# A change to a kernel

A Trainium2 kernel in Tile for eight cores. Each change is traced through the code before it is run; then its result is given, and at the end why.

## The inputs

From the reference program:

~~~python
D_MODEL = 1024
BATCH = 1
SEQ = 256
DEPTH = 1
C_CONV = D_MODEL
K_CONV = 31
HEAD_DIM = 64
N_HEADS = D_MODEL // HEAD_DIM
N_KV_HEADS = N_HEADS // 8
GROUP = N_HEADS // N_KV_HEADS
WINDOW = 128
Q_BLOCK = 128
N_EXPERTS = 32
TOP_K = 4
D_FF = D_MODEL
SWIGLU_LIMIT = 7.0
SWIGLU_ALPHA = 1.702
MOE_BLOCK = 128
EPS = 1e-5
N_GLU = 2 * C_CONV
N_Q = N_HEADS * HEAD_DIM
N_KV = N_KV_HEADS * HEAD_DIM
N_GATE = 2 * D_MODEL
N_IN = N_GLU + N_Q + 2 * N_KV + N_GATE
kernel_name = "hybrid_conformer_swa_sink_alibi_moe"
_drawn_inputs = setup_float32
def setup_float32(seed: int = 0) -> dict:
    key = jax.random.key(0)
    ks = jax.random.split(key, 26)
    f = jnp.float32
    nrm = lambda k, shape, s: jax.random.normal(k, shape, f) * s
    D, F, E = D_MODEL, D_FF, N_EXPERTS
    return {
        "x": nrm(ks[0], (BATCH, SEQ, D), 1.0),
        "g_mix": 1.0 + nrm(ks[1], (D,), 0.05),
        "w_in": nrm(ks[2], (D, N_IN), D ** -0.5),
        "b_in": nrm(ks[3], (N_IN,), 0.02),
        "conv_w": nrm(ks[4], (K_CONV, C_CONV), K_CONV ** -0.5),
        "conv_b": nrm(ks[5], (C_CONV,), 0.02),
        "conv_ln_g": 1.0 + nrm(ks[6], (C_CONV,), 0.05),
        "conv_ln_b": nrm(ks[7], (C_CONV,), 0.02),
        "w_conv_out": nrm(ks[8], (C_CONV, D), C_CONV ** -0.5),
        "b_conv_out": nrm(ks[9], (D,), 0.02),
        "attn_sinks": nrm(ks[10], (N_HEADS,), 0.5),
        "w_attn_out": nrm(ks[11], (N_Q, D), N_Q ** -0.5),
        "b_attn_out": nrm(ks[12], (D,), 0.02),
        "w_out": nrm(ks[13], (D, D), D ** -0.5),
        "g_ffn": 1.0 + nrm(ks[14], (D,), 0.05),
        "w_router": nrm(ks[15], (D, E), D ** -0.5),
        "b_router": nrm(ks[16], (E,), 0.01),
        "w_gate": nrm(ks[17], (E, D, F), D ** -0.5),
        "b_gate": nrm(ks[18], (E, F), 0.02),
        "w_up": nrm(ks[19], (E, D, F), D ** -0.5),
        "b_up": nrm(ks[20], (E, F), 0.02),
        "w_down": nrm(ks[21], (E, F, D), F ** -0.5),
        "b_down": nrm(ks[22], (E, D), 0.02),
        "g_final": 1.0 + nrm(ks[23], (D,), 0.05),
    }
def setup_float32(seed=0):
    import zlib
    import numpy as np
    out = dict(_drawn_inputs(seed))
    spreads = {}
    factors = {'conv_ln_b': 3.074, 'b_gate': 6.501, 'b_up': 8.0, 'b_down': 6.139}
    for name, (base, spread) in spreads.items():
        noise = np.random.default_rng([zlib.crc32(name.encode()), seed]).standard_normal(out[name].shape)
        drawn = base * np.exp(spread * noise) if base else spread * noise
        out[name] = __import__('jax').numpy.asarray(drawn.astype(out[name].dtype))
    for name, factor in factors.items():
        out[name] = (out[name] * factor).astype(out[name].dtype)
    return out
def setup_inputs():
    return {k: jnp.asarray(v).astype(jnp.bfloat16) for k, v in setup_float32(0).items()}
~~~

## The kernel

This version passes the check below.

~~~python
from contextlib import ExitStack
from concourse import mybir
import concourse.bass as bass
import numpy as np
BF = mybir.dt.bfloat16
F32 = mybir.dt.float32
ALU = mybir.AluOpType
ACT = mybir.ActivationFunctionType
AX = mybir.AxisListType
ENG = mybir.EngineType
G8 = [list(range(8))]
EIGHT = ("core_a", "core_b", "hbm")
CAP = 64
NBUF = 7
NBUF2 = 3
DEPTH = 4
W2 = (7, 8, 9)
EPS = 1e-5
def input_shard_spec():
    v8 = (EIGHT,)
    return {
        "conv_b": v8, "conv_ln_g": v8, "conv_ln_b": v8, "b_conv_out": v8, "b_attn_out": v8,
        "conv_w": (None, EIGHT),
        "w_conv_out": (None, EIGHT), "w_attn_out": (None, EIGHT), "w_out": (EIGHT, None),
        "w_gate": (EIGHT, None, None), "w_up": (EIGHT, None, None), "w_down": (EIGHT, None, None),
        "b_gate": (EIGHT, None), "b_up": (EIGHT, None), "b_down": (EIGHT, None),
        "attn_sinks": (EIGHT,),
    }
def kernel(tc, ins, outs):
    nc = tc.nc
    V, S, P, T, Y = nc.vector, nc.scalar, nc.gpsimd, nc.tensor, nc.sync
    slopes_np = np.array([[-(2.0 ** (-(i + 1) / 2.0)) for i in range(16)]], dtype=np.float32)
    slopes_d = nc.inline_tensor(slopes_np, name="slopes_d")
    def row(ap):
        return ap.rearrange("(o n) -> o n", o=1)
    with ExitStack() as es:
        sb = es.enter_context(tc.sbuf_pool(name="sb", bufs=1))
        wp = es.enter_context(tc.tile_pool(name="wts", bufs=NBUF))
        pp = es.enter_context(tc.psum_pool(name="ps", bufs=8))
        late = es.enter_context(ExitStack())
        early_cm = tc.sbuf_pool(name="early", bufs=1)
        early = early_cm.__enter__()
        es.enter_context(tc.manual_schedule(engines={ENG.PE, ENG.DVE, ENG.Activation, ENG.Pool, ENG.SP}))
        STAG = dict(xg="ug", rv2="og", fin="hfa", ysb="part", part2="rv", x3="sg0", hfb="OT", ob="OT", rmoj="u10", rmfj="u10",
                    hTf="u11", wrf="sg1", g4="aT1", sli="aT0")
        ETAG = dict(wca="x", junk2="hT", sc="dg", gt="wkk", st="pT", dgr="e6", t0="e1", za="e1", tb="e2", sq="e3", vsb="e3b", w1="e4", w2="e5", qw="e1", kw="e2", gw0="e2", gw1="e5",
                    t1="e1", d_="e4", th="e5", dd="e6", yy="dg", dgv="e2")
        def tl(shape, dt=BF, name=None):
            return sb.tile(shape, dt, name=name, tag=STAG.get(name, name))
        def el(shape, dt=BF, name=None):
            return early.tile(shape, dt, name=name, tag=ETAG.get(name, name))
        def ps(name):
            return pp.tile([128, 512], F32, tag="ps", name=name)
        def psb(name):
            return pp.tile([128, 1024], BF, tag="ps", name=name)
        onf = tl([128, 128], F32, name="onf")
        V.memset(onf[:], 1.0 / 1024.0)
        stg = tl([8, 512], F32, name="stg")
        ug = tl([128, 8, 256], name="ug")
        og = tl([128, 8, 256], name="og")
        rv = tl([128, 8, 256], name="rv")
        hfa = tl([128, 2, 1024], name="hfa")
        Wa = tl([128, 2, 32], F32, name="Wa")
        prev = []
        def paced(out, in_, depth=DEPTH):
            d = Y.dma_start(out=out, in_=in_)
            if depth and len(prev) >= depth:
                tc.add_manual_dep(d.ins, prev[-depth].ins.name, mybir.DependencyInfo(mybir.DependencyClass.Sync, mybir.DependencyReason.DATA), reason="pace")
            prev.append(d)
        x = el([128, 2, 1024], name="x")
        xd = ins["x"][0].rearrange("(t p) d -> p t d", p=128)
        b_in = ins["b_in"]
        rowa = tl([50, 128], name="rowa")
        rowb = tl([44, 128], name="rowb")
        wi = ins["w_in"].rearrange("(k p) n -> p k n", p=128)
        wz = el([128, 8, 6, 128], name="wz")
        wo = el([128, 1024], name="wo")
        for t in range(2):
            Y.dma_start(out=x[:, t, :], in_=xd[:, t, :])
        Y.dma_start(out=rowa[42:50, :], in_=ins["g_mix"].rearrange("(j n) -> j n", j=8))
        Y.dma_start(out=rowa[0:42, :], in_=b_in.rearrange("(j n) -> j n", j=42))
        Y.dma_start(out=rowb[0:31, :], in_=ins["conv_w"][:, :])
        Y.dma_start(out=rowb[31:32, :], in_=row(ins["conv_b"]))
        pid = nc.partition_id()
        c128 = pid * 128
        kv = pid // 4
        for j, off in ((0, 0), (1, 1024)):
            S.dma_start(out=wz[:, :, j, :], in_=wi[:, :, bass.ds(c128 + off, 128)])
        wkk = el([128, 8, 128], name="wkk")
        Y.dma_start(out=wkk[:, :, 0:64], in_=wi[:, :, bass.ds(kv * 64 + 3072, 64)])
        Y.dma_start(out=wz[:, :, 2, :], in_=wi[:, :, bass.ds(c128 + 2048, 128)])
        Y.dma_start(out=wz[:, :, 3, 64:128], in_=wi[:, :, bass.ds(kv * 64 + 3200, 64)])
        for j, off in ((4, 3328), (5, 4352)):
            paced(wz[:, :, j, :], wi[:, :, bass.ds(c128 + off, 128)])
        iop = el([128, 128], F32, name="iop")
        P.iota(iop[:], [[1, 128]], base=0, channel_multiplier=-1, allow_small_or_imprecise_dtypes=True)
        mh = tl([128, 2], F32, name="mh")
        V.memset(mh[:], -0.5)
        wrm = tl([128, 2], F32, name="wrm")
        S.activation(wrm[:], mh[:, 0:2], ACT.Tanh)
        onb = tl([128, 128], name="onb")
        V.memset(onb[:], 1.0)
        idb = tl([128, 128], name="idb")
        V.tensor_scalar(idb[:], iop[:], 0.0, None, ALU.is_equal)
        idf = tl([128, 128], F32, name="idf")
        V.tensor_scalar(idf[:], iop[:], 0.0, None, ALU.is_equal)
        on1 = tl([128, 128], F32, name="on1")
        V.memset(on1[:], 1.0)
        u = el([128, 286], name="u")
        V.memset(u[:, 0:30], 0.0)
        def warm(n):
            p_ = ps("warm")
            for i in range(2 * n):
                T.matmul(p_[:, 0:128], onb[:], onb[:], start=True, stop=True)
        kb = tl([128, 1], name="kb")
        for h in range(2):
            P.dma_start(out=kb[h * 64:(h + 1) * 64, :], in_=b_in[3072:3200].rearrange("(n o) -> n o", o=1)[bass.ds(kv * 64, 64), :])
        slp = tl([128, 2], F32, name="slp")
        P.dma_start(out=slp[:], in_=slopes_d[:, bass.ds(pid * 2, 2)].broadcast_to([128, 2]))
        dst = el([128, 384], F32, name="dst")
        P.iota(dst[:, 0:128], [[-1, 128]], base=0, channel_multiplier=1, allow_small_or_imprecise_dtypes=True)
        P.iota(dst[:, 128:384], [[-1, 256]], base=128, channel_multiplier=1, allow_small_or_imprecise_dtypes=True)
        with tc.collective(replica_groups=G8, shared_outs=[stg[:], ug[:], og[:], rv[:], hfa[:], Wa[:]], sems=9) as cc:
            warm(10)
            ss = tl([128, 2], F32, name="ss")
            junk = el([128, 1024], name="junk2")
            V.scalar_tensor_tensor(junk[:], x[:, 0, :], 1.0, x[:, 0, :], ALU.mult, ALU.mult, accum_out=ss[:, 0:1])
            S.activation(junk[:], x[:, 1, :], ACT.Square, accum_out=ss[:, 1:2])
            pts = [psb(f"hTp{k2}") for k2 in range(4)]
            def xt(t):
                for k in range(8):
                    T.transpose(pts[k // 2][:, (k % 2) * 256 + t * 128: (k % 2) * 256 + (t + 1) * 128], x[:, t, k * 128:(k + 1) * 128], idb[:])
            xt(0)
            pr = psb("pr")
            T.transpose(pr[:, 0:50], rowa[:], idb[0:50, 0:50])
            xt(1)
            cv = tl([128, 50], F32, name="cv")
            V.tensor_copy(cv[:], pr[:, 0:50])
            hT = el([128, 8, 256], name="hT")
            rs = tl([128, 2], F32, name="rs")
            for k2 in range(4):
                if k2 < 2:
                    V.tensor_tensor(hT[:, 2 * k2:2 * k2 + 2, :], pts[k2][:, 0:512].rearrange("p (a b) -> p a b", a=2),
                                    cv[:, 42 + 2 * k2:44 + 2 * k2].unsqueeze(2).broadcast_to([128, 2, 256]), ALU.mult)
                    if k2 == 0:
                        V.tensor_scalar(rs[:], ss[:], 1.0 / 1024.0, EPS, ALU.mult, ALU.add)
                else:
                    for kk in range(2):
                        k = k2 * 2 + kk
                        S.activation(hT[:, k, :], pts[k2][:, kk * 256:(kk + 1) * 256], ACT.Copy, scale=cv[:, 42 + k:43 + k])
            P.tensor_tensor(rs[:], rs[:], mh[:, 0:2], ALU.pow)
            def zmm(j, name):
                p_ = ps(name)
                for k in range(8):
                    T.matmul(p_[:, 0:256], wz[:, k, j, :], hT[:, k, :], start=(k == 0), stop=(k == 7))
                return p_
            prw = psb("prw")
            T.transpose(prw[:, 0:32], rowb[0:32, :], idb[0:32, 0:32])
            cw = tl([128, 32], F32, name="cw")
            V.tensor_scalar(cw[:, 0:31], prw[:, 0:31], 0.5, None, ALU.mult)
            V.tensor_copy(cw[:, 31:32], prw[:, 31:32])
            cb = tl([128, 5], F32, name="cb")
            V.tensor_copy(cb[:, 0:3], cv[:, 0:24].rearrange("p (j e) -> p j e", e=8)[:, :, bass.ds(pid, 1)])
            V.tensor_copy(cb[:, 3:5], cv[:, 26:42].rearrange("p (j e) -> p j e", e=8)[:, :, bass.ds(pid, 1)])
            hb = tl([128, 5], F32, name="hb")
            V.tensor_scalar(hb[:], cb[:], 0.5, None, ALU.mult)
            pa = zmm(0, "pglua")
            dgr = el([128, 2, 128], F32, name="dgr")
            for t in range(2):
                V.tensor_scalar(dgr[:, t, :], idf[:], rs[:, t:t + 1], None, ALU.mult)
            prb = ps("prb")
            T.matmul(prb[:, 0:256], on1[:], dgr[:].rearrange("p a b -> p (a b)"), start=True, stop=True)
            rb = el([128, 256], F32, name="rb")
            pb = zmm(1, "pglub")
            dg = el([128, 31, 128], name="dg")
            def diag(eng, lo, hi):
                for k in range(lo, hi):
                    if eng is S:
                        S.activation(dg[:, k, :], idb[:], ACT.Copy, scale=cw[:, k:k + 1])
                    else:
                        eng.tensor_scalar(dg[:, k, :], idb[:], cw[:, k:k + 1], None, ALU.mult)
            diag(V, 0, 5)
            diag(S, 8, 11)
            diag(P, 14, 20)
            S.copy(rb[:], prb[:, 0:256])
            w1 = el([128, 256], F32, name="w1")
            V.tensor_tensor(w1[:], pa[:, 0:256], rb[:], ALU.mult)
            za = el([128, 256], F32, name="za")
            S.activation(za[:], w1[:], ACT.Identity, bias=cb[:, 0:1])
            w2 = el([128, 256], F32, name="w2")
            V.tensor_tensor(w2[:], pb[:, 0:256], rb[:], ALU.mult)
            tb = el([128, 256], F32, name="tb")
            S.activation(tb[:], w2[:], ACT.Tanh, bias=hb[:, 1:2], scale=0.5)
            diag(V, 5, 8)
            diag(S, 11, 14)
            V.scalar_tensor_tensor(u[:, 30:286], tb[:], 1.0, za[:], ALU.add, ALU.mult)
            diag(V, 20, 31)
            P.tensor_copy(wkk[:, :, 64:128], wkk[:, :, 0:64])
            pc = ps("pconv")
            for k in range(31):
                T.matmul(pc[:, 0:256], dg[:, k, :], u[:, k:k + 256], start=(k == 0), stop=(k == 30))
            P.affine_select(dst[:, 0:128], dst[:, 0:128], [[-1, 128]], ALU.is_ge, 1e30, base=0, channel_multiplier=1)
            P.affine_select(dst[:, 128:384], dst[:, 128:384], [[-1, 256]], ALU.is_ge, 1e30, base=128, channel_multiplier=1)
            P.affine_select(dst[:, 128:384], dst[:, 128:384], [[1, 256]], ALU.is_ge, 1e30, base=-1, channel_multiplier=-1)
            snk = tl([128, 2], name="snk")
            P.dma_start(out=snk[:], in_=row(ins["attn_sinks"]).broadcast_to([128, 2]))
            bv = tl([128, 64], name="bv")
            P.dma_start(out=bv[:], in_=row(b_in[3200:3328])[:, bass.ds(kv * 64, 64)].broadcast_to([128, 64]))
            rowc = tl([12, 128], name="rowc")
            for i, nm in enumerate(("conv_ln_g", "conv_ln_b", "b_conv_out", "b_attn_out")):
                P.dma_start(out=rowc[i:i + 1, :], in_=row(ins[nm]))
            P.dma_start(out=rowc[4:12, :], in_=ins["g_ffn"].rearrange("(j n) -> j n", j=8))
            vsb = el([128, 256], name="vsb")
            V.tensor_scalar(vsb[:], pc[:, 0:256], cw[:, 31:32], None, ALU.add)
            sq = el([128, 256], name="sq")
            S.activation(sq[:], vsb[:], ACT.Square)
            st = el([1, 512], F32, name="st")
            pst = [ps("pstat0"), ps("pstat1")]
            T.matmul(pst[0][0:1, 0:256], onb[:, 0:1], vsb[:], start=True, stop=True)
            T.matmul(pst[1][0:1, 0:256], onb[:, 0:1], sq[:], start=True, stop=True)
            V.tensor_copy(st[:, 0:256], pst[0][0:1, 0:256])
            S.copy(st[:, 256:512], pst[1][0:1, 0:256])
            inc = cc.remote_dma_broadcast_einops(stg[:], st[:], remote_sem=cc.sems[0], repeat="R p f -> S (R p) f")
            cc.wait_inc(cc.sems[0], inc, acquire=[stg[:]])
            wca = el([128, 2, 8, 128], name="wca")
            for i, nm in enumerate(("w_conv_out", "w_attn_out")):
                paced(wca[:, i, :, :], ins[nm].rearrange("(k p) n -> p k n", p=128))
            paced(wo[:], ins["w_out"][:, :])
            pk = ps("pk")
            for k in range(8):
                T.matmul(pk[:, 0:256], wkk[:, k, :], hT[:, k, :], start=(k == 0), stop=(k == 7))
            kbf = tl([128, 1], F32, name="kbf")
            V.tensor_copy(kbf[:], kb[:])
            kw = el([128, 256], F32, name="kw")
            V.tensor_tensor(kw[:], pk[:, 0:256], rb[:], ALU.mult)
            kT = el([128, 256], name="kT")
            V.tensor_scalar(kT[:], kw[:], kbf[:], None, ALU.add)
            pq = zmm(2, "pq")
            qw = el([128, 256], F32, name="qw")
            V.tensor_tensor(qw[:], pq[:, 0:256], rb[:], ALU.mult)
            qT = el([128, 256], name="qT")
            V.tensor_scalar(qT[:], qw[:], cb[:, 2:3], 0.125, ALU.add, ALU.mult)
            pv = ps("pv")
            vv = el([128, 2, 64], name="vv")
            for t in range(2):
                for k in range(8):
                    T.matmul(pv[:, t * 64:(t + 1) * 64], hT[:, k, t * 128:(t + 1) * 128], wz[:, k, 3, 64:128], start=(t + k == 0), stop=(t == 1 and k == 7))
            sc = el([128, 2, 384], F32, name="sc")
            mx = tl([128, 2, 2], F32, name="mx")
            for hd in range(2):
                p_ = ps(f"psc{hd}")
                r = slice(hd * 64, hd * 64 + 64)
                T.matmul(p_[:, 0:128], qT[r, 0:128], kT[r, 0:128], start=True, stop=False)
                T.matmul(p_[:, 128:384], qT[r, 128:256], kT[r, 0:256], start=False, stop=True)
                V.scalar_tensor_tensor(sc[:, hd, :], dst[:], slp[:, hd:hd + 1], p_[:, 0:384], ALU.mult, ALU.add)
            snf = tl([128, 2, 1], F32, name="snf")
            nm_ = tl([128, 2, 2], F32, name="nm_")
            ee = tl([128, 2, 2], F32, name="ee")
            V.tensor_reduce(mx[:, :, 0:1], sc[:, :, 0:128], AX.X, ALU.max)
            V.tensor_copy(snf[:, :, 0], snk[:])
            V.tensor_reduce(mx[:, :, 1:2], sc[:, :, 128:384], AX.X, ALU.max)
            for t in range(2):
                V.scalar_tensor_tensor(vv[:, t, :], pv[:, t * 64:(t + 1) * 64], rs[:, t:t + 1], bv[:], ALU.mult, ALU.add)
            V.tensor_tensor(mx[:], mx[:], snf[:].broadcast_to([128, 2, 2]), ALU.max)
            V.tensor_scalar(nm_[:], mx[:], -1.0, None, ALU.mult)
            V.tensor_tensor(ee[:], nm_[:], snf[:].broadcast_to([128, 2, 2]), ALU.add)
            sm = tl([128, 2, 2], F32, name="sm")
            pe = el([128, 2, 384], name="pe")
            for hd in range(2):
                for n, sl in ((0, slice(0, 128)), (1, slice(128, 384))):
                    S.activation(pe[:, hd, sl], sc[:, hd, sl], ACT.Exp, bias=nm_[:, hd, n:n + 1], accum_out=sm[:, hd, n:n + 1])
            S.activation(ee[:], ee[:], ACT.Exp)
            gt = el([128, 2, 256], F32, name="gt")
            gw = [zmm(4, "pgate0")]
            pm = ps("pmean")
            for t in range(2):
                for i in range(2):
                    T.matmul(pm[:, t * 2 + i:t * 2 + i + 1], stg[:, i * 256 + t * 128:i * 256 + (t + 1) * 128], onf[0:8, 0:1], start=(t + i == 0), stop=(t + i == 2))
            pmb = ps("pmb")
            T.matmul(pmb[:, 0:256], onf[0:8, :], stg[:, 0:256], start=True, stop=True)
            pr2 = psb("pr2")
            T.transpose(pr2[:, 0:12], rowc[:], idb[0:12, 0:12])
            gw.append(zmm(5, "pgate1"))
            va = tl([128, 2], F32, name="va")
            pmv = pm[:, 0:4].rearrange("p (t i) -> p i t", t=2)
            vm = tl([128, 2], F32, name="vm")
            V.tensor_copy(vm[:], pmv[:, 0, :])
            V.tensor_tensor(va[:], vm[:], vm[:], ALU.mult)
            V.scalar_tensor_tensor(va[:], pmv[:, 1, :], EPS, va[:], ALU.add, ALU.subtract)
            P.tensor_tensor(va[:], va[:], mh[:], ALU.pow)
            cl = tl([128, 14], F32, name="cl")
            V.tensor_copy(cl[:, 0:12], pr2[:, 0:12])
            V.tensor_scalar(cl[:, 12:14], pr2[:, 0:2], 0.5, None, ALU.mult)
            t0 = el([128, 256], F32, name="t0")
            V.tensor_scalar(t0[:], pc[:, 0:256], cw[:, 31:32], None, ALU.add)
            V.tensor_tensor(t0[:], t0[:], pmb[:, 0:256], ALU.subtract)
            dgv = el([128, 2, 128], F32, name="dgv")
            for t in range(2):
                V.tensor_scalar(dgv[:, t, :], idf[:], va[:, t:t + 1], None, ALU.mult)
            T.matmul(pmb[:, 256:512], on1[:], dgv[:].rearrange("p a b -> p (a b)"), start=True, stop=True)
            V.tensor_tensor(sm[:], sm[:], ee[:], ALU.add)
            V.reciprocal(sm[:], sm[:])
            for hd in range(2):
                for n, sl in ((0, slice(0, 128)), (1, slice(128, 384))):
                    V.tensor_scalar(pe[:, hd, sl], pe[:, hd, sl], sm[:, hd, n:n + 1], None, ALU.mult)
            d_ = el([128, 256], F32, name="d_")
            V.tensor_tensor(d_[:], t0[:], pmb[:, 256:512], ALU.mult)
            dd = el([128, 256], F32, name="dd")
            V.tensor_scalar(dd[:], d_[:], cl[:, 12:13], cl[:, 13:14], ALU.mult, ALU.add)
            th = el([128, 256], F32, name="th")
            S.activation(th[:], dd[:], ACT.Tanh)
            pT = el([128, 2, 3, 128], name="pT")
            for hd in range(2):
                p_ = psb(f"ppT{hd}")
                for b in range(3):
                    T.transpose(p_[:, b * 128:(b + 1) * 128], pe[:, hd, b * 128:(b + 1) * 128], idb[:])
                pt_ = p_[:, 0:384].rearrange("p (a b) -> p a b", a=3)
                if hd == 0:
                    V.tensor_copy(pT[:, hd, :, :], pt_)
                else:
                    S.copy(pT[:, hd, :, :], pt_)
            uT = el([128, 256], name="uT")
            V.scalar_tensor_tensor(uT[:], th[:], 1.0, dd[:], ALU.add, ALU.mult)
            incu = cc.remote_dma_broadcast_einops(ug[:], uT[:], remote_sem=cc.sems[1], repeat="R p f -> S p R f")
            po = ps("po")
            for hd in range(2):
                r = slice(hd * 64, hd * 64 + 64)
                T.matmul(po[r, 0:128], vv[:, 0, :], pT[:, hd, 0, :], start=True, stop=False)
                T.matmul(po[r, 128:256], vv[:, 0, :], pT[:, hd, 1, :], start=False, stop=False)
                T.matmul(po[r, 128:256], vv[:, 1, :], pT[:, hd, 2, :], start=False, stop=True)
            oT = el([128, 256], name="oT")
            V.tensor_copy(oT[:], po[:, 0:256])
            inco = cc.remote_dma_broadcast_einops(og[:], oT[:], remote_sem=cc.sems[2], repeat="R p f -> S p R f")
            cc.wait_inc(cc.sems[1], incu, acquire=[ug[:]])
            cc.wait_inc(cc.sems[2], inco, acquire=[og[:]])
            for i in range(2):
                g_ = el([128, 256], F32, name=f"gw{i}")
                V.tensor_tensor(g_[:], gw[i][:, 0:256], rb[:], ALU.mult)
                S.activation(gt[:, i, :], g_[:], ACT.Tanh, bias=hb[:, 3 + i:4 + i], scale=0.5)
                S.activation(gt[:, i, :], gt[:, i, :], ACT.Copy, bias=0.5, scale=0.5)
            xo = tl([128, 256], name="xo")
            wr = tl([128, 8, 32], name="wr")
            br = tl([32, 32], name="br")
            g4 = tl([4, 2, 256], name="g4")
            bgu = tl([128, 3, 4, 128], name="bgu")
            V.memset(bgu[:], 0.0)
            for t in range(2):
                P.dma_start(out=xo[t * 64:(t + 1) * 64, :], in_=xd[:, t, :][bass.ds(pid * 16, 16), :].rearrange("p (q f) -> (p q) f", q=4))
            P.dma_start(out=wr[:], in_=ins["w_router"].rearrange("(k p) n -> p k n", p=128))
            P.dma_start(out=br[:], in_=row(ins["b_router"]).broadcast_to([32, 32]))
            for i, nm in enumerate(("g_ffn", "g_final")):
                P.dma_start(out=g4[:, i, :], in_=ins[nm].rearrange("(q f) -> q f", q=4))
            sli = tl([4, 128], F32, name="sli")
            P.iota(sli[:].rearrange("p (a b) -> p a b", b=4), [[0, 32], [1, 4]], base=0, channel_multiplier=-1, allow_small_or_imprecise_dtypes=True)
            blk = tl([128, 128], F32, name="blk")
            P.affine_select(blk[:].rearrange("p (a b) -> p a b", b=4), onf[:].rearrange("p (a b) -> p a b", b=4),
                            [[-4, 32], [0, 4]], ALU.is_ge, 0.0, base=0, channel_multiplier=1)
            P.affine_select(blk[:].rearrange("p (a b) -> p a b", b=4), blk[:].rearrange("p (a b) -> p a b", b=4),
                            [[4, 32], [0, 4]], ALU.is_ge, 0.0, base=3, channel_multiplier=-1)
            wrf = tl([128, 8, 32], F32, name="wrf")
            P.tensor_tensor(wrf[:], wr[:], cl[:, 4:12].unsqueeze(2).broadcast_to([128, 8, 32]), ALU.mult)
            brf = tl([32, 32], F32, name="brf")
            P.tensor_copy(brf[:], br[:])
            io64 = tl([128, CAP], F32, name="io64")
            P.iota(io64[:], [[1, CAP]], base=1, channel_multiplier=0, allow_small_or_imprecise_dtypes=True)
            upt = tl([128, 128], name="upt")
            V.tensor_scalar(upt[:], iop[:], 0.0, None, ALU.is_gt)
            warm(8)
            yy = el([128, 2, 256], F32, name="yy")
            for i, a_ in enumerate((ug, og)):
                p_ = ps(f"py{i}")
                for r in range(8):
                    T.matmul(p_[:, 0:256], wca[:, i, r, :], a_[:, r, :], start=(r == 0), stop=(r == 7))
                V.scalar_tensor_tensor(yy[:, i, :], p_[:, 0:256], cl[:, 2 + i:3 + i], gt[:, i, :], ALU.add, ALU.mult)
            yT = el([128, 256], name="yT")
            V.tensor_tensor(yT[:], yy[:, 0, :], yy[:, 1, :], ALU.add)
            part = tl([128, 2048], name="part")
            incs = []
            for t in range(2):
                for hf_ in range(2):
                    p_ = ps(f"px{t}{hf_}")
                    T.matmul(p_[:], yT[:, t * 128:(t + 1) * 128], wo[:, hf_ * 512:(hf_ + 1) * 512], start=True, stop=True)
                    o_ = part[:, t * 1024 + hf_ * 512: t * 1024 + (hf_ + 1) * 512]
                    if hf_ == 0:
                        V.tensor_copy(o_, p_[:])
                    else:
                        S.copy(o_, p_[:])
                inc = cc.remote_dma_broadcast_einops(rv[t * 64:(t + 1) * 64, :, :], part[:, t * 1024:(t + 1) * 1024], remote_sem=cc.sems[3 + t], rearrange="R (S p) (q f) -> S (p q) R f", sizes=dict(q=4))
                incs.append(inc)
            for t in range(2):
                cc.wait_inc(cc.sems[3 + t], incs[t], acquire=[rv[t * 64:(t + 1) * 64, :, :]])
            sel = tl([4, 128], name="sel")
            V.tensor_scalar(sel[:], sli[:], 0.0, None, ALU.is_equal)
            pgq = ps("pgq")
            T.matmul(pgq[:], sel[:], g4[:].rearrange("p a b -> p (a b)"), start=True, stop=True)
            gq = tl([128, 2, 256], name="gq")
            V.tensor_copy(gq[:].rearrange("p a b -> p (a b)"), pgq[:])
            sft = tl([128, 8, CAP], name="sft")
            for i, nm in enumerate(("b_gate", "b_up", "b_down")):
                P.dma_start(out=bgu[0:8, i, :, :], in_=ins[nm].rearrange("e (t f) -> t e f", t=8))
            P.tensor_scalar(bgu[0:8, 2, :, :], bgu[0:8, 2, :, :], 2.0, None, ALU.mult)
            warm(12)
            p2 = ps("px2")
            for r in range(8):
                T.matmul(p2[:, 0:256], idb[:], rv[:, r, :], start=(r == 0), stop=(r == 7))
            x2 = tl([128, 256], F32, name="x2")
            V.tensor_tensor(x2[:], p2[:, 0:256], xo[:], ALU.add)
            def sumsq(src, nm):
                s1 = tl([128, 1], F32, name=nm + "s")
                jk = tl([128, 256], F32, name=nm + "j")
                S.activation(jk[:], src, ACT.Square, accum_out=s1[:])
                return s1
            def rstd(pz, n, nm):
                r1 = tl([n, 1], F32, name=nm)
                V.tensor_scalar(r1[:], pz, EPS, None, ALU.add)
                P.tensor_tensor(r1[:], r1[:], mh[0:n, 0:1], ALU.pow)
                return r1
            s1 = sumsq(x2[:], "rmf")
            pht = ps("pht")
            for j in range(2):
                T.transpose(pht[:, j * 128:(j + 1) * 128], x2[:, j * 128:(j + 1) * 128], idf[:])
            hTf = tl([128, 2, 4, 32], F32, name="hTf")
            V.tensor_copy(hTf[:], pht[:, 0:256].rearrange("p (j a q) -> p j q a", j=2, q=4))
            pz = ps("pz")
            T.matmul(pz[0:32, 0:1], blk[:].rearrange("p (a b) -> p a b", b=4)[:, :, 0], s1[:], start=True, stop=True)
            pz2 = ps("pz2")
            T.matmul(pz2[:, 0:1], blk[:], s1[:], start=True, stop=True)
            r32 = rstd(pz[0:32, 0:1], 32, "r32")
            r128 = rstd(pz2[:, 0:1], 128, "r128")
            pl = ps("plog")
            for q in range(4):
                for j in range(2):
                    T.matmul(pl[0:32, 0:32], hTf[:, j, q, :], wrf[:, q * 2 + j, :], start=(q + j == 0), stop=(q == 3 and j == 1))
            lg = tl([32, 32], F32, name="lg")
            V.scalar_tensor_tensor(lg[:], pl[0:32, 0:32], r32[:], brf[:], ALU.mult, ALU.add)
            m8 = tl([32, 8], F32, name="m8")
            V.max(m8[:], lg[:])
            nmx = tl([32, 1], F32, name="nmx")
            V.tensor_scalar(nmx[:], m8[:, 0:1], -1.0, None, ALU.mult)
            ex = tl([32, 32], F32, name="ex")
            S.activation(ex[:], lg[:], ACT.Exp, bias=nmx[:])
            hfb = tl([128, 256], name="hfb")
            V.scalar_tensor_tensor(hfb[:], x2[:], r128[:], gq[:, 0, :], ALU.mult, ALU.mult)
            inch = [cc.remote_dma_broadcast_einops(hfa[:, t, :], hfb[t * 64:(t + 1) * 64, :], remote_sem=cc.sems[5 + t], repeat="R (p q) f -> S (R p) (q f)", sizes=dict(q=4)) for t in range(2)]
            sl_ = tl([32, 1], F32, name="sl_")
            ew = tl([32, 32], F32, name="ew")
            V.scalar_tensor_tensor(ew[:], lg[:], m8[:, 3:4], ex[:], ALU.is_ge, ALU.mult, accum_out=sl_[:])
            V.reciprocal(sl_[:], sl_[:])
            V.tensor_scalar(ew[:], ew[:], sl_[:], None, ALU.mult)
            incw = [cc.remote_dma_broadcast_einops(Wa[:, t, :], ew[t * 16:(t + 1) * 16, :], remote_sem=cc.sems[7 + t], repeat="R p e -> S (R p) e") for t in range(2)]
            for t in range(2):
                cc.wait_inc(cc.sems[5 + t], inch[t], acquire=[hfa[:, t, :]])
            for t in range(2):
                cc.wait_inc(cc.sems[7 + t], incw[t], acquire=[Wa[:, t, :]])
            warm(14)
            V.tensor_scalar(sft[:], iop[:, 0:8].unsqueeze(2).broadcast_to([128, 8, CAP]), 0.0, None, ALU.is_equal)
        early_cm.__exit__(None, None, None)
        wp2 = late.enter_context(tc.tile_pool(name="wts2", bufs=NBUF2, reuse_waits="tile"))
        wt = {}
        def stream(e, nm):
            t_ = (wp2 if len(wt) in W2 else wp).tile([128, 8, 1024], BF, tag="w", name=f"{nm}{e}")
            src = ins[nm][e].rearrange("(k p) n -> p k n", p=128)
            for k in range(8):
                paced(t_[:, k, :], src[:, k, :])
            wt[(e, nm)] = t_
        for e in range(4):
            stream(e, "w_gate")
            stream(e, "w_up")
            if e:
                stream(e - 1, "w_down")
        stream(3, "w_down")
        Wl = tl([128, 2, 4], F32, name="Wl")
        mk = tl([128, 2, 4], name="mk")
        V.tensor_scalar(mk[:], Wa[:, :, bass.ds(pid * 4, 4)], 0.0, None, ALU.is_gt)
        V.tensor_copy(Wl[:], Wa[:, :, bass.ds(pid * 4, 4)])
        pp_ = ps("ppos")
        T.matmul(pp_[:, 0:4], upt[:], mk[:, 0, :], start=True, stop=False)
        T.matmul(pp_[:, 4:8], onb[:], mk[:, 0, :], start=False, stop=False)
        T.matmul(pp_[:, 4:8], upt[:], mk[:, 1, :], start=False, stop=True)
        pos = tl([128, 2, 4], F32, name="pos")
        V.scalar_tensor_tensor(pos[:], pp_[:, 0:8].rearrange("p (t e) -> p t e", t=2), 1.0, mk[:], ALU.add, ALU.mult)
        O = tl([128, 8, CAP], name="O")
        V.tensor_tensor(O[:], io64[:].unsqueeze(1).broadcast_to([128, 8, CAP]), pos[:].rearrange("p t e -> p (t e)").unsqueeze(2).broadcast_to([128, 8, CAP]), ALU.is_equal)
        xg = tl([128, 8, 4 * CAP], name="xg")
        for k2 in range(4):
            p_ = ps(f"pg{k2}")
            for kk in range(2):
                k = k2 * 2 + kk
                for t in range(2):
                    T.matmul(p_[:, kk * 256:(kk + 1) * 256], hfa[:, t, k * 128:(k + 1) * 128],
                             O[:, t * 4:(t + 1) * 4, :].rearrange("p e s -> p (e s)"), start=(t == 0), stop=(t == 1))
            o_ = xg[:, k2 * 2:k2 * 2 + 2, :].rearrange("p a b -> p (a b)")
            if k2 % 2 == 0:
                V.tensor_copy(o_, p_[:])
            else:
                S.copy(o_, p_[:])
        OW = tl([128, 8, CAP], name="OW")
        hw = tl([128, 8], F32, name="hw")
        V.tensor_scalar(hw[:], Wl[:].rearrange("p t e -> p (t e)"), 0.5, None, ALU.mult)
        P.tensor_tensor(OW[:], O[:], hw[:].unsqueeze(2).broadcast_to([128, 8, CAP]), ALU.mult)
        ysb = tl([128, 2, 1024], name="ysb")
        aTs = {}
        def gate_up(e):
            pgu = []
            for i, nm in enumerate(("w_gate", "w_up")):
                w_ = wt[(e, nm)]
                p_ = ps(f"p{nm}{e}")
                T.matmul(p_[:], bgu[:, i, e, :], sft[:].rearrange("p a b -> p (a b)"), start=True, stop=False)
                for k in range(8):
                    for ft in range(8):
                        o_ = p_[:, ft * 64:(ft + 1) * 64]
                        T.matmul(o_, w_[:, k, ft * 128:(ft + 1) * 128], xg[:, k, e * CAP:(e + 1) * CAP], start=False, stop=(k == 7 and ft == 7))
                pgu.append(p_)
            g1 = sb.tile([128, 512], BF, tag=f"g1{e % 2}", name=f"g1_{e}")
            V.tensor_scalar(g1[:], pgu[0][:], 7.0, None, ALU.min)
            sg = sb.tile([128, 512], BF, tag=f"sg{e % 2}", name=f"sg_{e}")
            S.activation(sg[:], g1[:], ACT.Tanh, scale=0.851)
            u1 = sb.tile([128, 512], BF, tag=f"u1{e % 2}", name=f"u1_{e}")
            V.tensor_scalar(u1[:], pgu[1][:], 7.0, -7.0, ALU.min, ALU.max)
            V.scalar_tensor_tensor(g1[:], u1[:], 1.0, g1[:], ALU.add, ALU.mult)
            aT = sb.tile([128, 8, CAP], BF, tag=f"aT{e % 2}", name=f"aT_{e}")
            V.scalar_tensor_tensor(aT[:].rearrange("p a b -> p (a b)"), sg[:], 1.0, g1[:], ALU.add, ALU.mult)
            aTs[e] = aT
        yTs = {}
        def down(e):
            wd = wt[(e, "w_down")]
            p_ = ps(f"pyt{e}")
            T.matmul(p_[:], bgu[:, 2, e, :], sft[:].rearrange("p a b -> p (a b)"), start=True, stop=False)
            for k in range(8):
                for dt in range(8):
                    T.matmul(p_[:, dt * 64:(dt + 1) * 64], wd[:, k, dt * 128:(dt + 1) * 128], aTs[e][:, k, :], start=False, stop=(k == 7 and dt == 7))
            yt = sb.tile([128, 8, CAP], BF, tag=f"sg{e % 2}", name=f"yt{e}")
            S.copy(yt[:].rearrange("p a b -> p (a b)"), p_[:])
            yTs[e] = yt
        def turn(e):
            r = slice((e % 2) * 64, (e % 2) * 64 + 64)
            p_ = psb(f"pyr{e}")
            for dt in range(8):
                T.transpose(p_[r, dt * 128:(dt + 1) * 128], yTs[e][:, dt, :], idb[:])
            V.tensor_copy(ysb[r, e // 2, 0:512], p_[r, 0:512])
            S.copy(ysb[r, e // 2, 512:1024], p_[r, 512:1024])
        def down_last():
            e = 3
            wd = wt[(e, "w_down")]
            r = slice(64, 128)
            py = [ps(f"pyd{e}{hf_}") for hf_ in range(2)]
            for dt in range(8):
                T.matmul(py[dt // 4][r, (dt % 4) * 128:(dt % 4 + 1) * 128], sft[:, dt, :], bgu[:, 2, e, :], start=(dt % 4 == 0), stop=False)
            for ft in range(8):
                for hf_ in range(2):
                    T.matmul(py[hf_][r, :], aTs[e][:, ft, :], wd[:, ft, hf_ * 512:(hf_ + 1) * 512], start=False, stop=(ft == 7))
            V.tensor_copy(ysb[r, e // 2, 0:512], py[0][r, :])
            S.copy(ysb[r, e // 2, 512:1024], py[1][r, :])
        gate_up(0)
        pow_ = psb("pow")
        for pr_ in range(2):
            for t in range(2):
                T.transpose(pow_[:, (pr_ * 2 + t) * 128:(pr_ * 2 + t + 1) * 128],
                            OW[:, t * 4 + pr_ * 2: t * 4 + pr_ * 2 + 2, :].rearrange("p e s -> p (e s)"), idb[:])
        OT = tl([128, 2, 2, 128], name="OT")
        V.tensor_copy(OT[:].rearrange("p a b c -> p (a b c)"), pow_[:, 0:512])
        gate_up(1)
        down(0)
        gate_up(2)
        turn(0)
        down(1)
        gate_up(3)
        turn(1)
        down(2)
        part2 = tl([128, 2048], name="part2")
        rv2 = tl([128, 8, 256], name="rv2")
        fin = tl([128, 2, 1024], name="fin")
        with tc.collective(replica_groups=G8, shared_outs=[rv2[:], fin[:]], sems=4) as cc:
            pcb = {}
            for t in range(2):
                for hf_ in range(2):
                    cs = slice(hf_ * 512, (hf_ + 1) * 512)
                    p_ = ps(f"pcb{t}{hf_}")
                    T.matmul(p_[:], OT[:, 0, t, :], ysb[:, 0, cs], start=True, stop=False)
                    pcb[(t, hf_)] = p_
            turn(2)
            down_last()
            incs = []
            for t in range(2):
                for hf_ in range(2):
                    cs = slice(hf_ * 512, (hf_ + 1) * 512)
                    p_ = pcb[(t, hf_)]
                    T.matmul(p_[:], OT[:, 1, t, :], ysb[:, 1, cs], start=False, stop=True)
                    o_ = part2[:, t * 1024 + hf_ * 512: t * 1024 + (hf_ + 1) * 512]
                    if hf_ == 0:
                        V.tensor_copy(o_, p_[:])
                    else:
                        S.copy(o_, p_[:])
                incs.append(cc.remote_dma_broadcast_einops(rv2[t * 64:(t + 1) * 64, :, :], part2[:, t * 1024:(t + 1) * 1024], remote_sem=cc.sems[t], rearrange="R (S p) (q f) -> S (p q) R f", sizes=dict(q=4)))
            for t in range(2):
                cc.wait_inc(cc.sems[t], incs[t], acquire=[rv2[t * 64:(t + 1) * 64, :, :]])
            p3 = ps("px3")
            T.matmul(p3[:, 0:256], idf[:], x2[:], start=True, stop=False)
            warm(7)
            for r in range(8):
                T.matmul(p3[:, 0:256], idb[:], rv2[:, r, :], start=False, stop=(r == 7))
            ob = tl([128, 256], name="ob")
            s1 = sumsq(p3[:, 0:256], "rmo")
            pz3 = ps("pz3")
            T.matmul(pz3[:, 0:1], blk[:], s1[:], start=True, stop=True)
            r3 = rstd(pz3[:, 0:1], 128, "r3")
            V.scalar_tensor_tensor(ob[:], p3[:, 0:256], r3[:], gq[:, 1, :], ALU.mult, ALU.mult)
            incs = [cc.remote_dma_broadcast_einops(fin[:, t, :], ob[t * 64:(t + 1) * 64, :], remote_sem=cc.sems[2 + t], repeat="R (p q) f -> S (R p) (q f)", sizes=dict(q=4)) for t in range(2)]
            for t in range(2):
                cc.wait_inc(cc.sems[2 + t], incs[t], acquire=[fin[:, t, :]])
        for t in range(2):
            Y.dma_start(out=outs[0][0][t * 128:(t + 1) * 128, :], in_=fin[:, t, :])
~~~

## The check

Each version is built for the chip and then run in the instruction-level simulator with its race detector on. The run must end, and the outputs must be finite and agree with the reference within bounds. A version can fail by a data race, a semaphore race, a deadlock, NaN or inf, wrong values, a read of memory that it has not written, or a refusal by the build. The simulator fills memory that was never written with NaN and refuses most reads of bytes that still belong to an earlier tile. Tile gives a tile its slot at its first write; tiles of one tag take their slots in the order in which the code first writes them, while other ready work may be reordered; a deadlock over slots is found when the kernel is built.

## Change 1, to the kernel above

~~~diff
--- before.py
+++ after.py
@@ -11,6 +11,7 @@
 G8 = [list(range(8))]
 EIGHT = ("core_a", "core_b", "hbm")
 CAP = 64
+OVF_ENGINES = (ENG.PE, ENG.DVE, ENG.Activation, ENG.Pool)
 NBUF = 7
 NBUF2 = 3
 DEPTH = 4
@@ -41,7 +42,7 @@
         early_cm = tc.sbuf_pool(name="early", bufs=1)
         early = early_cm.__enter__()
         es.enter_context(tc.manual_schedule(engines={ENG.PE, ENG.DVE, ENG.Activation, ENG.Pool, ENG.SP}))
-        STAG = dict(xg="ug", rv2="og", fin="hfa", ysb="part", part2="rv", x3="sg0", hfb="OT", ob="OT", rmoj="u10", rmfj="u10",
+        STAG = dict(ov="ug", hO="og", aO="rv", gO="u10", sO="sg0", uO="u11", xg="ug", rv2="og", fin="hfa", ysb="part", part2="rv", x3="sg0", hfb="OT", ob="OT", rmoj="u10", rmfj="u10",
                     hTf="u11", wrf="sg1", g4="aT1", sli="aT0")
         ETAG = dict(wca="x", junk2="hT", sc="dg", gt="wkk", st="pT", dgr="e6", t0="e1", za="e1", tb="e2", sq="e3", vsb="e3b", w1="e4", w2="e5", qw="e1", kw="e2", gw0="e2", gw1="e5",
                     t1="e1", d_="e4", th="e5", dd="e6", yy="dg", dgv="e2")
@@ -551,7 +552,16 @@
                     T.matmul(py[hf_][r, :], aTs[e][:, ft, :], wd[:, ft, hf_ * 512:(hf_ + 1) * 512], start=False, stop=(ft == 7))
             V.tensor_copy(ysb[r, e // 2, 0:512], py[0][r, :])
             S.copy(ysb[r, e // 2, 512:1024], py[1][r, :])
+        pcn = ps("pcn")
+        T.matmul(pcn[0:1, 0:8], onb[:, 0:1], mk[:].rearrange("p t e -> p (t e)"), start=True, stop=True)
+        cn = tl([1, 8], F32, name="cn")
+        V.tensor_copy(cn[:], pcn[0:1, 0:8])
+        V.tensor_tensor(cn[:, 0:4], cn[:, 0:4], cn[:, 4:8], ALU.add)
+        V.tensor_reduce(cn[:, 4:5], cn[:, 0:4], AX.X, ALU.max)
+        cni = tl([1, 1], mybir.dt.int32, name="cni")
+        V.tensor_copy(cni[:], cn[:, 4:5])
         gate_up(0)
+        most = nc.values_load(cni[:], engines=OVF_ENGINES, min_val=0, max_val=256)
         pow_ = psb("pow")
         for pr_ in range(2):
             for t in range(2):
@@ -566,6 +576,50 @@
         down(1)
         gate_up(3)
         turn(1)
+        ov = tl([128, 2, 1024], name="ov")
+        P.memset(ov[:], 0.0)
+        with tc.If(most > CAP):
+            Wov = tl([128, 2, 4], F32, name="Wov")
+            V.scalar_tensor_tensor(Wov[:], pos[:], CAP + 0.5, Wl[:], ALU.is_gt, ALU.mult)
+            V.tensor_scalar(Wov[:], Wov[:], 0.5, None, ALU.mult)
+            hO = tl([128, 8, 256], name="hO")
+            p_ = psb("phO")
+            for k2 in range(4):
+                for kk in range(2):
+                    for t in range(2):
+                        k = k2 * 2 + kk
+                        T.transpose(p_[:, kk * 256 + t * 128:kk * 256 + (t + 1) * 128], hfa[:, t, k * 128:(k + 1) * 128], idb[:])
+                V.tensor_copy(hO[:, 2 * k2:2 * k2 + 2, :].rearrange("p a b -> p (a b)"), p_[:, 0:512])
+            aO = tl([128, 8, 256], name="aO")
+            ow = [wp.tile([128, 8, 1024], BF, tag="w", name=f"ow{i}") for i in range(3)]
+            pO = [ps(f"pO{i}") for i in range(3)]
+            gO = tl([128, 256], name="gO")
+            sO = tl([128, 256], name="sO")
+            uO = tl([128, 256], name="uO")
+            for e in range(4):
+                for i, nm in enumerate(("w_gate", "w_up", "w_down")):
+                    P.dma_start(out=ow[i][:], in_=ins[nm][e].rearrange("(k p) n -> p k n", p=128))
+                for ft in range(8):
+                    for i in range(2):
+                        p_ = pO[i]
+                        T.matmul(p_[:, 0:256], bgu[:, i, e, :], sft[:, ft, 0:1].broadcast_to([128, 256]), start=True, stop=False)
+                        for k in range(8):
+                            T.matmul(p_[:, 0:256], ow[i][:, k, ft * 128:(ft + 1) * 128], hO[:, k, :], start=False, stop=(k == 7))
+                    V.tensor_scalar(gO[:], pO[0][:, 0:256], 7.0, None, ALU.min)
+                    S.activation(sO[:], gO[:], ACT.Tanh, scale=0.851)
+                    V.tensor_scalar(uO[:], pO[1][:, 0:256], 7.0, -7.0, ALU.min, ALU.max)
+                    V.scalar_tensor_tensor(gO[:], uO[:], 1.0, gO[:], ALU.add, ALU.mult)
+                    V.scalar_tensor_tensor(aO[:, ft, :], sO[:], 1.0, gO[:], ALU.add, ALU.mult)
+                for t in range(2):
+                    for hf_ in range(2):
+                        p_ = pO[2]
+                        for dt in range(4):
+                            for c in range(2):
+                                T.matmul(p_[c * 64:(c + 1) * 64, dt * 128:(dt + 1) * 128], sft[:, hf_ * 4 + dt, :], bgu[:, 2, e, :], start=(dt == 0), stop=False)
+                        for ft in range(8):
+                            T.matmul(p_[:], aO[:, ft, t * 128:(t + 1) * 128], ow[2][:, ft, hf_ * 512:(hf_ + 1) * 512], start=False, stop=(ft == 7))
+                        o_ = ov[:, t, hf_ * 512:(hf_ + 1) * 512]
+                        V.scalar_tensor_tensor(o_, p_[:], Wov[:, t, e:e + 1], o_, ALU.mult, ALU.add)
         down(2)
         part2 = tl([128, 2048], name="part2")
         rv2 = tl([128, 8, 256], name="rv2")
@@ -576,7 +630,8 @@
                 for hf_ in range(2):
                     cs = slice(hf_ * 512, (hf_ + 1) * 512)
                     p_ = ps(f"pcb{t}{hf_}")
-                    T.matmul(p_[:], OT[:, 0, t, :], ysb[:, 0, cs], start=True, stop=False)
+                    T.matmul(p_[:], idb[:], ov[:, t, cs], start=True, stop=False)
+                    T.matmul(p_[:], OT[:, 0, t, :], ysb[:, 0, cs], start=False, stop=False)
                     pcb[(t, hf_)] = p_
             turn(2)
             down_last()
~~~

### Trace

1. The hunks in order.
 - `OVF_ENGINES` names PE, DVE, Activation and Pool; SP is absent.
 - `STAG` gains `ov`→"ug", `hO`→"og", `aO`→"rv", `gO`→"u10", `sO`→"sg0", `uO`→"u11".
 - Before `gate_up(0)`, PSUM tile `pcn` and SBUF tiles `cn` and `cni` are added; after it comes a `values_load`.
 - After `turn(1)`, `ov` is memset on Pool. Then `tc.If(most > CAP)` holds an overflow path with `Wov`, `hO`, `aO`, three `ow` in pool `wp`, `phO`, `pO0..2`, `gO`, `sO`, `uO`.
 - `pcb` now starts with `idb` times `ov`, and the `OT` product takes `start=False`.

2. Space. New own tags in `sb` are `cn` (32 B), `cni` (4 B) and `Wov` (32 B), about 96 B with padding to 32. The rest reuse tags.
 - The late phase has `wp` 7 × 16384 = 114688 and `wp2` 3 × 16384 = 49152. `sb` comes to 18944 (`onf`, `stg`, `ug`, `og`, `rv`, `hfa`) + 12768 (`Wa` to `sel`, `bgu` and `part` included) + 3072 (`gq`, `sft`, `x2`) + 384 + 3072 (`OT`, `O`, `OW`) + 8192 (the eight `g1/sg/aT/u1` tags) + about 930 of small tiles: about 47360.
 - The sum is 211200 of about 212,800, leaving about 1,600. The 96 bytes fit.
 - The early phase has about 48704 beside 162048, leaving about 2,000. That fits too.

3. Do the reused tags have matching sizes? `ov` is 2×1024×2 = 4096 B and `ug` is 8×256×2 = 4096. `hO` and `aO` are 4096 against `og` and `rv`. `gO`, `sO`, `uO` are 512 in slots of 1024. All fit.

4. Are the tags first written in a workable order?
 - "ug": `ug`, `xg`, `ov`. `xg` is last read by `gate_up(3)`'s matmuls, which precede `P.memset(ov[:], 0.0)`. That memset waits for PE, and PE does not wait for Pool there.
 - "sg0": `sg_0`, `yt0`, `sg_2`, `sO`, `yt2`. `sO` comes after `gate_up(2)`, and `yt2` is written in `down(2)`, after the branch.
 - "u10": `rmfj`, `u1_0`, `u1_2`, `gO`, `rmoj`. "u11": `hTf`, `u1_1`, `u1_3`, `uO`.
 - "og": `og`, `hO`, `rv2`. "rv": `rv`, `aO`, `part2`.
 No tile needs a slot whose holder is read later than it on a waiting queue.

5. Is `hfa` still alive in the branch? It reads `hfa[:, t, ...]`, and `fin` takes that tag only in the second collective. The last reader now is the transpose into `phO`, printed before `with tc.collective(... shared_outs=[rv2[:], fin[:]]`. The order stands.

6. The `wp` slots. Streams 0..6 take seven slots; 7, 8, 9 go to `wp2`; 10 (`w_down2`) and 11 (`w_down3`) take the slots of `w_gate0` and `w_up0`. The `ow` tiles need three of `w_gate1`, `w_up1`, `w_down0`, `w_gate2`, `w_up2`. These are last read by `gate_up(1)`, `down(0)` and `gate_up(2)`, all before the branch. Tiles 10 and 11 stay live for `down(2)` and `down_last`. No cycle.

7. PSUM slots. The branch holds `phO` and three `pO`: four of eight. Before it, `turn(1)`'s tile and `gate_up(3)`'s pair release without help from later code. After it, `down(2)` takes one, the four `pcb` tiles four, `turn(2)` one and `down_last` two: 4+1+2 = 7 once `pyt2` is copied out. The count of the collective is unchanged, since `ov` is added into the same banks.

8. The count.
 - `T.matmul(pcn[0:1, 0:8], onb[:, 0:1], mk...)` is bf16 [128,1] by [128,8], giving per-column counts of selected tokens, ordered t then e.
 - `cn[:, 0:4] + cn[:, 4:8]` gives the four experts' counts. The max goes to `cn[:, 4:5]`, whose old value has been consumed. At most 256 is exact in fp32, and `cni` converts to int32.
 - `mk` is written by `V.tensor_scalar(mk[:], ...)` before `ppos`.
 - All operands sit on partition 0, so VectorE's different-quadrant hazard does not arise.

9. Could the load deadlock? PE's `pcn` matmul is ahead of `gate_up(0)`, VectorE's copy to `cni` is ahead of its own `gate_up(0)` work, and all four engines load afterwards. Pool's load follows `OW`, which needs only `O` and `hw`. Dependencies point backwards on every queue. SP has no value, but no SP instruction stands in the branch: its DMAs are `P.dma_start`.

10. Is the branch taken? Each expert gets 256×4/32 = 32 tokens on average with near-even random routing; `b_router` is 0.01 and not scaled up. More than 64 is unlikely. It is traced anyway.
 - `Wov`: `pos` is 1-based, and `is_gt 64.5` selects exactly the tokens that `io64` (1..64) misses; times `Wl` times 0.5, as `hw` does.
 - k2 = 0: transposes fill columns 0..511 of `phO` for k = 0, 1, both t, and the copy goes to `hO[:, 0:2, :]`; k2 = 3 gives k = 6, 7. The reused `phO` is serialised by Tile.
 - Bias: `sft[:, ft, 0:1]` is 1 on partition ft, so the matmul with `bgu[:, i, e, :]` broadcasts bias row ft. The operand is a step-0 read of 256 columns, legal as a moving operand.
 - Activation: `gO`, `sO`, `uO` repeat `gate_up`'s formula, doubled.
 - Down: for dt = 0, c = 0 and 1 start on partitions 0-63 and 64-127. The Trainium skill's PSUM page says such a start clears the bank only in the quadrants written, so neither half destroys the other. dt = 1..3 find clear bits and overwrite; the eight products then add. `bgu[..., 2]` is doubled, and `Wov`'s 0.5 undoes it.
 - `V.scalar_tensor_tensor(o_, p_, Wov, o_, ...)` has one tensor from PSUM, as that page requires, and adds in place over identical addresses.

11. If the branch is skipped, what of the orders it held? `yt2` over `sg_2`: `down(2)` needs `aT_2`, whose VectorE instruction was the reader of `sg_2`, so that is ordered anyway. `rv2` and `part2` follow readers finished long before. PE's `pyt2` may take a slot that `pO` held, whose earlier holder was perhaps `gate_up(3)`'s PSUM, read by VectorE. That wait must survive an untaken block. Tile generates all semaphores and treats an `If` as a discrete unit; how it joins the two paths is not printed, so no fault can be shown here.

12. `ov` when skipped: Pool has written all 4096 bytes per partition with zero, so `idb` times `ov` reads initialised data and opens each `pcb` bank with zeros. `OT[:, 0, t, :]` with `start=False` and later `OT[:, 1, ...]` accumulate. `ov` has tokens on partitions, like `part2`, so rows match when taken too. ScalarE and VectorE leave those banks alone until the stop.

13. Weighing. No printed line gives a cycle, a missing write or an illegal operand, and the arithmetic is right on both paths. The riskiest new access is the read of `ov` in `pcb`, closed by the unconditional `P.memset(ov[:], 0.0)` before the branch. What remains is the joining of waits around the `If` under the manual schedule, and a build rule on the register load. The forecast is a pass.

Verdict before the run: it passes the check (chance of passing: 69 in 100).

### Result

The version passed the check.

## Why change 1 passed

A near version deadlocked:

~~~text
concourse.bass_interp.DeadlockException: Deadlock detected!
Tile ow_gate0_1682 (needed by I-1652, BassTileConditionalBlock from kernel.py::581) is waiting for a slot of tag 'w' of pool 'wts' (bufs=7); only 2 of that tag's slots are held (by w_down2_840, w_down3_849), but this control-flow block can't start until as many are free as its body uses.
If the tiles on a line above must be live at the same time, raise bufs= for their tag or give some of them another tag.
Core 0, ins I-2891, InstMatmult from kernel.py::529 deadlocked waiting for instruction I-1652, BassTileConditionalBlock from kernel.py::581 to start in instruction I-2891
[cut]
~~~

From that version to this one:

~~~diff
--- before.py
+++ after.py
@@ -584,6 +584,6 @@
             V.tensor_scalar(Wov[:], Wov[:], 0.5, None, ALU.mult)
             hO = tl([128, 8, 256], name="hO")
+            p_ = psb("phO")
             for k2 in range(4):
-                p_ = psb(f"phO{k2}")
                 for kk in range(2):
                     for t in range(2):
@@ -592,29 +592,26 @@
                 V.tensor_copy(hO[:, 2 * k2:2 * k2 + 2, :].rearrange("p a b -> p (a b)"), p_[:, 0:512])
             aO = tl([128, 8, 256], name="aO")
+            ow = [wp.tile([128, 8, 1024], BF, tag="w", name=f"ow{i}") for i in range(3)]
+            pO = [ps(f"pO{i}") for i in range(3)]
+            gO = tl([128, 256], name="gO")
+            sO = tl([128, 256], name="sO")
+            uO = tl([128, 256], name="uO")
             for e in range(4):
-                ow = []
-                for nm in ("w_gate", "w_up", "w_down"):
-                    w_ = wp.tile([128, 8, 1024], BF, tag="w", name=f"o{nm}{e}")
-                    P.dma_start(out=w_[:], in_=ins[nm][e].rearrange("(k p) n -> p k n", p=128))
-                    ow.append(w_)
+                for i, nm in enumerate(("w_gate", "w_up", "w_down")):
+                    P.dma_start(out=ow[i][:], in_=ins[nm][e].rearrange("(k p) n -> p k n", p=128))
                 for ft in range(8):
-                    pq_ = []
                     for i in range(2):
-                        p_ = ps(f"pO{i}{e}{ft}")
+                        p_ = pO[i]
                         T.matmul(p_[:, 0:256], bgu[:, i, e, :], sft[:, ft, 0:1].broadcast_to([128, 256]), start=True, stop=False)
                         for k in range(8):
                             T.matmul(p_[:, 0:256], ow[i][:, k, ft * 128:(ft + 1) * 128], hO[:, k, :], start=False, stop=(k == 7))
-                        pq_.append(p_)
-                    gO = tl([128, 256], name="gO")
-                    V.tensor_scalar(gO[:], pq_[0][:, 0:256], 7.0, None, ALU.min)
-                    sO = tl([128, 256], name="sO")
+                    V.tensor_scalar(gO[:], pO[0][:, 0:256], 7.0, None, ALU.min)
                     S.activation(sO[:], gO[:], ACT.Tanh, scale=0.851)
-                    uO = tl([128, 256], name="uO")
-                    V.tensor_scalar(uO[:], pq_[1][:, 0:256], 7.0, -7.0, ALU.min, ALU.max)
+                    V.tensor_scalar(uO[:], pO[1][:, 0:256], 7.0, -7.0, ALU.min, ALU.max)
                     V.scalar_tensor_tensor(gO[:], uO[:], 1.0, gO[:], ALU.add, ALU.mult)
                     V.scalar_tensor_tensor(aO[:, ft, :], sO[:], 1.0, gO[:], ALU.add, ALU.mult)
                 for t in range(2):
                     for hf_ in range(2):
-                        p_ = ps(f"pOd{e}{t}{hf_}")
+                        p_ = pO[2]
                         for dt in range(4):
                             for c in range(2):
~~~

The easiest place to break was the slots that the `tc.If` body demands when it starts. The near version's message states the rule: the block "can't start until as many are free as its body uses". That body allocated `w_ = wp.tile(...)` inside `for e in range(4)` over three names: 12 tiles of tag 'w', against `NBUF = 7` with `w_down2` and `w_down3` holding two. The message does not print how many the body uses; whether that is its twelve tiles or all seven slots of the tag, it is more than the five left, so the block could not start and `InstMatmult` waited for it.

Here `ow = [wp.tile(...) for i in range(3)]` stands outside the loop. Three slots are needed and five can be free: those of `w_gate1`, `w_up1`, `w_down0`, `w_gate2` and `w_up2`, last read by `gate_up(1)`, `down(0)` and `gate_up(2)` before the block. Later experts write the same tiles with `P.dma_start(out=ow[i][:], ...)`, and Tile orders each rewrite behind the earlier matmuls.

PSUM changed likewise. The near body named 4 `phO` tiles, 64 gate and up tiles and 16 down tiles, 84 against `bufs=8`; this one names `phO` and three `pO`, four. `gO`, `sO` and `uO`, 32 tiles each in one-slot tags, were also moved out of the loops. The message names only tag 'w', so whether these tags or PSUM would have been refused as well is not shown. The unconditional `P.memset(ov[:], 0.0)` also keeps `pcb` defined when the branch is skipped.

On a chip. No chip run of this version is shown, and a pass in the simulator leaves that open.

The trace in hindsight. Step 6 decided it: "The `ow` tiles need three" of five freeable slots; the message confirms `w_down2` and `w_down3` as the two held. It did not state that a block needs its slots free at the start.

Step 2's space count holds: with the 29 tiles of one 32 B unit counted apart as "about 930" (928), `sb` comes to 47360 and about 1,600 bytes are left, so the new 96 bytes fit.

Step 11 rested on an unprinted join of waits; the pass settles it for the path the simulator took. Step 13 ranked `ov` as riskiest, though the near version broke at slot demand. Whether the branch was taken is not printed, so step 10's overflow arithmetic may be not run.

To carry over. When tiles are allocated inside a `tc.If` body, count every tile of each tag that the unrolled body allocates: if so many slots can be free before the block starts, its demand on that tag is met. Allocating once outside the inner loop and rewriting keeps that count small.
